# A change to a kernel

A Trainium2 kernel in raw Bass. Each change is traced through the code before it is run; then its result is given, and at the end why.

## The inputs

From the reference program:

~~~python
D_MODEL = 1024
BATCH = 1
SEQ = 2048
DEPTH = 1
DEC_BATCH = 1
DEC_SEQ = 64
PAST_LEN = 512
CHUNK = 64
EPS = 1e-6
NEG_INF = -1e30
A_HEADS = 8
A_KV_HEADS = 2
A_HEAD_DIM = 64
A_GROUP = A_HEADS // A_KV_HEADS
A_WIDTH = A_HEADS * A_HEAD_DIM
A_KV_WIDTH = A_KV_HEADS * A_HEAD_DIM
WINDOW = 128
WIN_CHUNKS = WINDOW // CHUNK
ROPE_DIM = A_HEAD_DIM // 4
ROPE_THETA = 500000.0
ATTN_SCALE = A_HEAD_DIM ** -0.5
B_HEADS = 4
B_KEY_DIM = 128
B_VAL_DIM = 128
B_KEY_WIDTH = B_HEADS * B_KEY_DIM
B_WIDTH = B_HEADS * B_VAL_DIM
COL_SIZES = (A_WIDTH, A_KV_WIDTH, A_KV_WIDTH, A_WIDTH,
             B_KEY_WIDTH, B_KEY_WIDTH, B_WIDTH, B_WIDTH,
             D_MODEL, D_MODEL)
W_IN_COLS = (A_WIDTH + 2 * A_KV_WIDTH + A_WIDTH + 2 * B_KEY_WIDTH
             + 2 * B_WIDTH + 2 * D_MODEL)
kernel_name = 'hybrid_swa_sink_hgrn2_gated_merge_stream_step'
_drawn_inputs = setup_inputs
def setup_inputs(seed: int = 0) -> dict:
    key = jax.random.key(seed)
    ks = jax.random.split(key, 16)
    f32 = jnp.float32
    nrm = jax.random.normal
    return {
        'x_prompt': nrm(ks[0], (BATCH, SEQ, D_MODEL), f32),
        'x_sample': nrm(ks[1], (DEC_BATCH, DEC_SEQ, D_MODEL), f32),
        'cache_attn_k': nrm(ks[2], (DEPTH, DEC_BATCH, WINDOW, A_KV_HEADS, A_HEAD_DIM), f32),
        'cache_attn_v': nrm(ks[3], (DEPTH, DEC_BATCH, WINDOW, A_KV_HEADS, A_HEAD_DIM), f32),
        'state_hgrn': 0.5 * nrm(ks[4], (DEPTH, DEC_BATCH, B_HEADS, B_KEY_DIM, B_VAL_DIM), f32),
        'norm_gain': 1.0 + 0.01 * nrm(ks[5], (DEPTH, D_MODEL), f32),
        'w_in': nrm(ks[6], (DEPTH, D_MODEL, W_IN_COLS), f32) * D_MODEL ** -0.5,
        'attn_sinks': 0.5 * nrm(ks[7], (DEPTH, A_HEADS), f32),
        'hgrn_lb_logits': 0.1 * nrm(ks[8], (DEPTH + 1, B_KEY_WIDTH), f32),
        'hgrn_norm_gain': 1.0 + 0.01 * nrm(ks[9], (DEPTH, B_WIDTH), f32),
        'w_branch_a': nrm(ks[10], (DEPTH, A_WIDTH, D_MODEL), f32) * A_WIDTH ** -0.5,
        'w_branch_b': nrm(ks[11], (DEPTH, B_WIDTH, D_MODEL), f32) * B_WIDTH ** -0.5,
        'w_out': nrm(ks[12], (DEPTH, D_MODEL, D_MODEL), f32) * D_MODEL ** -0.5,
        'final_norm_gain': 1.0 + 0.01 * nrm(ks[13], (D_MODEL,), f32),
    }
def setup_inputs(seed=0):
    import zlib
    import numpy as np
    out = dict(_drawn_inputs(seed))
    spreads = {}
    factors = {'norm_gain': 5.022, 'attn_sinks': 8.0, 'hgrn_norm_gain': 8.0, 'final_norm_gain': 5.483}
    for name, (base, spread) in spreads.items():
        noise = np.random.default_rng([zlib.crc32(name.encode()), seed]).standard_normal(out[name].shape)
        drawn = base * np.exp(spread * noise) if base else spread * noise
        out[name] = __import__('jax').numpy.asarray(drawn.astype(out[name].dtype))
    for name, factor in factors.items():
        out[name] = (out[name] * factor).astype(out[name].dtype)
    return out
~~~

## The kernel

This version passes the check below. Parts that the changes do not touch are left out, as marked.

~~~python
from contextlib import ExitStack
import concourse.mybir as mybir
F32 = mybir.dt.float32
F32R = mybir.dt.float32r
BF16 = mybir.dt.bfloat16
I32 = mybir.dt.int32
ACT = mybir.ActivationFunctionType
ALU = mybir.AluOpType
AX = mybir.AxisListType
P = 128
D_MODEL = 1024
SEQ, DEC_SEQ = 2048, 64
CHUNK = 64
EPS = 1e-6
NEG_INF = -1e30
WINDOW = 128
HEAD_DIM = 64
A_KV = 2
A_GROUP = 4
ATTN_SCALE = HEAD_DIM ** -0.5
ROPE_DIM = HEAD_DIM // 4
ROPE_THETA = 500000.0
PAST_LEN = 512
B_HEADS = 4
CHUNKS = (SEQ + DEC_SEQ) // CHUNK
GROUPS = 3
NCH = CHUNKS // GROUPS
T = NCH * CHUNK
SUBS = [(0, 5), (5, NCH)]
HALF = max(b - a for a, b in SUBS) * CHUNK
KT = D_MODEL // P
TILES = [(i * P, min(P, T - i * P)) for i in range((T + P - 1) // P)]
NT = len(TILES)
MERGES = D_MODEL // P
START = 16
BLOCKS = (["ak", "av", "bf0"] + [f"aq{j}" for j in range(A_GROUP)]
# ... lines 37 to 40 left out
NB = len(BLOCKS)
BLOCK = {n: b for b, n in enumerate(BLOCKS)}
SLOTS = 4
SKIP = [BLOCK[f"mb{j}"] for j in range(-(-NB // SLOTS) * SLOTS - NB)]
SLOT = [(b + sum(b >= k for k in SKIP)) % SLOTS for b in range(NB)]
def before(b):
    older = [c for c in range(b) if SLOT[c] == SLOT[b]]
    return (older[-1], 0) if older else (max(c for c in range(NB) if SLOT[c] == SLOT[b]), 1)
def nth_in_slot(b):
    return sum(SLOT[c] == SLOT[b] for c in range(b))
FIRST = 3
PER_SLOT = [sum(s == k for s in SLOT) for k in range(SLOTS)]
X_STEPS = [("x_square", 0, 0), ("x_sum", 0, 0), ("x_square", 1, 0), ("x_split", 0, 0),
           ("x_sum", 1, 0), ("x_split", 1, 0)]
OUT_BANKS = [3, 4, 5, 0, 1, 2]
def steps(last):
    out = []
    def block(n):
        return [(kind, n, s) for s in range(2) for kind in ("proj", "evac")]
    hgrn = [["kend_t0", "kend_t1"], ["v_t0", "v_t1"], ["scores_b0", "scores_b1"], ["update0"],
            [], ["read_out0", "read_out1"], [], ["sum_sq0", "sum_sq1"]]
    def recurrence(n, h):
        return [(k[:-1], h, int(k[-1])) for k in hgrn[n]] if h >= 0 else []
    out += [(kind, n, s) for s in range(2) for n in ("ak", "av", "bf0") for kind in ("proj", "evac")]
    for n in ["aq0", "aq1"]:
        out += block(n)
    out += [("v_win", r, 0) for r in range(3)] + [("k_win", 0, 0)]
    for n in ["aq2", "aq3"]:
        out += block(n)
    heads = [(f"{n}{h}", s) for h in range(B_HEADS) for n in ("bf", "bq", "bi", "bg") for s in range(2)]
    for n, half in list(enumerate(heads))[2:]:
        h, i, k = n // 8, n % 8, (n - 2) // 2
        out.append(("proj", *half))
        chunk = [("attend", k - 2, 0)] if n % 2 else [("probs_t", k - 2, 0), ("scores", k, 0)]
        parts = [[t for t in chunk if 0 <= t[1] < NCH], [("evac", *half)], recurrence(i, h - 1)]
        order = {0: (2, 0, 1), 3: (0, 1, 2)}.get(i, (0, 2, 1))
        out += [t for j in order for t in parts[j]]
        if n % 2 == 0:
            out += [(kind, c, 0) for kind, c in (("softmax", k), ("normalise", k - 1)) if 0 <= c < NCH]
        if i == 4:
            out.append(("keys", h, 0))
        if i == 0 and h >= 2:
            out.append(("finish", h - 2, 0))
    gates = [(f"ag{j}", s) for j in range(A_GROUP) for s in range(2)]
    for n, half in enumerate(gates):
        parts = [("evac", *half)], recurrence(n, B_HEADS - 1)
        out += [("proj", *half)] + (parts[1] + parts[0] if n == 1 else parts[0] + parts[1])
        if n == 4:
            out.append(("finish", B_HEADS - 2, 0))
    out.append(("finish", B_HEADS - 1, 0))
    for j in range(MERGES):
        out += [(n, j, s) for n in ("ma", "mb", "ya", "yb") for s in range(2)]
    for p in range(KT):
        if not last:
            out += {0: X_STEPS[:1], 1: X_STEPS[1:2], 2: X_STEPS[2:4], 4: X_STEPS[4:]}.get(p, [])
        out.append(("out", p // 4, p % 4))
    return out
def banks(step):
    kind, a, b = step
    return {"v_win": [7 - a], "k_win": [4], "scores": [3, 4], "probs_t": [5], "attend": [6],
            "kend_t": [7 - b], "v_t": [7 - b], "scores_b": [7 - 2 * b], "update": [3, 4, 5, 6, 7],
            "read_out": [7 - b], "sum_sq": [7 - 2 * b], "x_sum": [6 + a]}.get(kind, [])
# ... lines 103 to 117 left out
PLAN = {last: plan(last) for last in (False, True)}
USES = PLAN[False][2]
PRIOR = [int(b in (6, 7)) for b in range(8)]
UPDATE_BANKS = {5: [0, 2], 3: [4, 6], 4: [1, 3, 5, 7], 7: [8, 10], 6: [9]}
UPDATE_BANK = {c: b for b, cs in UPDATE_BANKS.items() for c in cs}
def program(nc, x, x_t, w, cache_k, cache_v, state, norm_gain, sinks, lb_logits, hgrn_gain, final_gain,
# ... lines 124 to 127 left out
    top = [base]
    def sb(name, shape, dt=F32, at=None):
        size = 2 if dt == BF16 else 4
        for n in shape[1:]:
            size *= n
        size = (size + 31) // 32 * 32
        if at is None:
            at = top[0]
            top[0] += size
        return nc.alloc_sbuf_tensor_at(name, shape, dt, offset=at), at, at + size
    def own(name, shape, dt=F32, at=None):
        return sb(name, shape, dt, at)[0]
    x_hi = own("x_hi", [P, KT, T], F32R)
    x_lo, at_x_lo, _ = sb("x_lo", [P, KT, T], F32R)
    x_raw = own("x_raw", [P, KT, T], F32, at_x_lo)
    ga_hi, at_ga_hi, _ = sb("ga_hi", [P, NCH, A_GROUP, CHUNK], F32R)
    gb_hi, at_gb_hi, _ = sb("gb_hi", [P, B_HEADS, T], F32R)
    ga_lo, at_ga_lo, _ = sb("ga_lo", [P, NCH, A_GROUP, CHUNK], F32R)
    gb_lo, at_gb_lo, _ = sb("gb_lo", [P, B_HEADS, T], F32R)
    q_rot = own("q_rot", [P, NCH, A_GROUP, CHUNK], F32, at_ga_hi)
    attn_o = own("attn_o", [P, NCH, A_GROUP, CHUNK], F32, at_ga_lo)
    q_dec = own("q_dec", [P, B_HEADS, T], F32, at_gb_hi)
    gate_b = own("gate_b", [P, B_HEADS, T], F32, at_gb_lo)
    res = own("res", [P, NT, D_MODEL], F32, at_ga_hi)
    w_hi, w_lo, w_raw = [], [], []
    for s in range(SLOTS):
        w_hi.append(own(f"w_hi{s}", [P, KT, P], F32R))
        t, at, _ = sb(f"w_lo{s}", [P, KT, P], F32R)
        w_lo.append(t)
        w_raw.append(own(f"w_raw{s}", [P, KT, P], F32, at))
    fgain = own("fgain", [P, D_MODEL])
    ident, ones = own("ident", [P, P]), own("ones", [P, P])
    ones_r = own("ones_r", [P, P], F32R)
    caus = own("caus", [P, P], I32)
    start_f = own("start_f", [P, T])
    end_one = own("end_one", [P, T], BF16)
    carry_s = own("carry_s", [P, B_HEADS, P])
    carry_k, carry_v = own("carry_k", [P, CHUNK]), own("carry_v", [P, CHUNK])
    s_first = own("s_first", [P, P])
    decay = own("decay", [P, B_HEADS, NCH])
    gain, gain_b = own("gain", [P, KT]), own("gain_b", [P, B_HEADS])
    sink, neg_sink = own("sink", [P, 4]), own("neg_sink", [P, 4])
    lb, one_lb, logit = own("lb", [P, 4]), own("one_lb", [P, 4]), own("logit", [P, 2, 4])
# ... lines 171 to 175 left out
    region = top[0]
    f, _, _ = sb("f", [P, T + 1])
    prod, rev, inv = own("prod", [P, T]), own("rev", [P, T]), own("inv", [P, T])
    keyb = own("keyb", [P, T])
    vb = own("vb", [P, T])
    kend_tok, v_tok, sc_t = own("kend_tok", [P, NT, P]), own("v_tok", [P, NT, P]), own("sc_t", [P, NT, P])
    st = own("st", [P, NCH, P])
    sq, at_sq, _ = sb("sq", [P, T])
    sq_lo = own("sq_lo", [P, T], F32R, at_sq)
    sq_hi, rs, ob = own("sq_hi", [P, T], F32R), own("rs", [P, T]), own("ob", [P, T])
# ... lines 186 to 201 left out
    x_acc = own("x_acc", [P, 2, 2, HALF])
    x_sq = own("x_sq", [P, 2, 2, HALF])
    assert top[0] <= attn_end, (top[0], attn_end)
    top[0] = attn_end
    cos, sin = own("cos", [P, T]), own("sin", [P, T])
    assert top[0] <= nc.sbuf_usable_end, (top[0], nc.sbuf_usable_end)
    pb = [nc.alloc_psum_tensor(f"bank{b}", [P, 512], F32) for b in range(8)]
    full = [nc.alloc_semaphore(f"bank{b}_full") for b in range(8)]
    read = [nc.alloc_semaphore(f"bank{b}_read") for b in range(8)]
    sem = nc.alloc_semaphore
    w_landed = [sem(f"w_landed{s}") for s in range(SLOTS)]
    w_high, w_split = sem("w_high"), sem("w_split")
    piece_used = sem("piece_used")
    consts_in, consts_made = sem("consts_in"), sem("consts_made")
    lb_max, lb_exp, lb_made = sem("lb_max"), sem("lb_exp"), sem("lb_made")
    rope_in, flags_in = sem("rope_in"), sem("flags_in")
    k_roped, q_roped, raw_free = sem("k_roped"), sem("q_roped"), sem("raw_free")
    windows_out = sem("windows_out")
    carried = sem("carried")
    row_max, probs_exp, probs_norm = sem("row_max"), sem("probs_exp"), sem("probs_norm")
    f_used, keys_made = sem("f_used"), sem("keys_made")
    sig_made = sem("sig_made")
    sq_high, sq_split = sem("sq_high"), sem("sq_split")
    first_made, first_out, last_made, last_out = (sem("first_made"), sem("first_out"),
                                                  sem("last_made"), sem("last_out"))
    ob_copied, finished, gated_a = sem("ob_copied"), sem("finished"), sem("gated_a")
    merged = sem("merged")
    x_landed = [[sem(f"x_landed{s}{q}") for q in range(4)] for s in range(2)]
    x_squared, x_added, x_summed = [[sem(f"{n}{s}") for s in range(2)]
                                    for n in ("x_squared", "x_added", "x_summed")]
    first_used = sem("first_used")
    x_scaled, x_high, x_split = sem("x_scaled"), sem("x_high"), sem("x_split")
    gain_in, logit_in = sem("gain_in"), sem("logit_in")
    res_in = [sem(f"res_in{i}") for i in range(NT)]
    summed, y_root, y_made, y_out = sem("summed"), sem("y_root"), sem("y_made"), sem("y_out")
    act_step, dve_step = sem("act_step"), sem("dve_step")
    def use(g, last, step, b):
        if g is None:
            return 0
        return PRIOR[b] + USES[b] * g + PLAN[last][0][step, b]
    def wait_full(eng, g, last, step, b):
        eng.wait_ge(full[b], use(g, last, step, b) + 1)
    def wait_read(eng, g, last, step, b):
        eng.wait_ge(read[b], START + use(g, last, step, b) + 1)
    def wait_block_read(eng, g, last, name):
        halves = [("proj", name, s) for s in range(2)]
        if bank_of(last, halves[0]) != bank_of(last, halves[1]):
            wait_read(eng, g, last, halves[0], bank_of(last, halves[0]))
        wait_read(eng, g, last, halves[1], bank_of(last, halves[1]))
    def wait_bank_free(eng, g, last, step, b):
        eng.wait_ge(read[b], START + use(g, last, step, b))
    def bank_of(last, step):
        return PLAN[last][1][step][0]
    def sub(s):
        return SUBS[s][0] * CHUNK, SUBS[s][1] * CHUNK
    def last_step_of(b):
        n = BLOCKS[b]
        if n.startswith("wab"):
            return ("yb", int(n[3:]), 1)
        if n[:2] in ("ma", "mb"):
            return (n[:2], int(n[2:]), 1)
        return ("proj", n, 1)
    def groups(eng, body):
        with eng.Fori(0, GROUPS - 1) as g:
            body(g, False)
        body(GROUPS - 1, True)
    def first_square(s, q):
        n = sub(s)[1] - sub(s)[0]
        tile, i = [[(x_sq, 0), (x_sq, 1), (x_acc, 1), (x_acc, 0)], [(x_sq, 0), (x_sq, 1), (x_acc, 1), (x_sq, 0)]][s][q]
        return tile[:, i, :, 0:n]
    def add_squares(eng, s, gn):
        n = sub(s)[1] - sub(s)[0]
        v = x_acc[:, s, :, 0:n]
        for q in range(1, 4):
            eng.wait_ge(x_squared[s], 4 * gn + q + 1)
            eng.tensor_tensor(v, v, x_sq[:, (3 * s + q - 1) % 2, :, 0:n], ALU.add).then_inc(x_added[s], 1)
            eng.wait_ge(x_added[s], 3 * gn + q)
        eng.tensor_tensor(v[:, 0], v[:, 0], v[:, 1], ALU.add).then_inc(x_summed[s], 1)
    block = ctx.enter_context(nc.Block())
    @block.sync
    def _(sp):
        def load_block(g, b, slots_wait, last=False):
            if slots_wait:
                c, back = before(b)
                gg = g - back
                if BLOCKS[c].startswith("wo"):
                    hf, kp = int(BLOCKS[c][2]), int(BLOCKS[c][3])
                    sp.wait_ge(piece_used, 8 * gg + 4 * hf + kp + 1)
                else:
                    s = last_step_of(c)
                    wait_full(sp, gg, last, s, bank_of(last, s))
            sp.dma_start(w_raw[SLOT[b]][:], w[b]).then_inc(w_landed[SLOT[b]], 16)
        def fetch_x(g, s):
            lo, hi = sub(s)
            for q in range(4):
                k = slice(2 * q, 2 * q + 2)
                sp.dma_start(x_raw[:, k, lo:hi], x_t[g, :, k, lo:hi]).then_inc(x_landed[s][q], 16)
        fetch_x(0, 0)
        sp.dma_start(gain[:], norm_gain).then_inc(gain_in, 16)
        load_block(0, 0, False)
        fetch_x(0, 1)
        load_block(0, 1, False)
        load_block(0, 2, False)
        for t, a in ((carry_k, cache_k), (carry_v, cache_v), (ident, identity), (caus, causal),
                     (gain_b, hgrn_gain), (sink, sinks), (carry_s, state),
                     (fgain, final_gain)):
            sp.dma_start(t[:], a).then_inc(consts_in, 16)
        load_block(0, 3, False)
        def body(g, last):
            sp.wait_ge(q_roped, START + A_GROUP * g)
            sp.dma_start(cos[:], rope_cos[g]).then_inc(rope_in, 16)
            sp.dma_start(sin[:], rope_sin[g]).then_inc(rope_in, 16)
            sp.wait_ge(row_max, START + NCH * g)
            sp.dma_start(amask[:], first_mask[g]).then_inc(flags_in, 16)
            sp.wait_ge(last_made, START + B_HEADS * g)
            sp.dma_start(keep[:], keep_state[g]).then_inc(flags_in, 16)
            for b in range(SLOTS, NB):
                load_block(g, b, True, last)
                if b == NB - 6 and not last:
                    s = ("mb", MERGES - 1, 1)
                    wait_full(sp, g, last, s, bank_of(last, s))
                    fetch_x(g + 1, 0)
                    fetch_x(g + 1, 1)
                if b == NB - 5:
                    s = ("yb", MERGES - 1, 1)
                    wait_full(sp, g, last, s, bank_of(last, s))
                    for i, (t0, n) in enumerate(TILES):
                        sp.dma_start(res[0:n, i, :], x[g, t0:t0 + n, :]).then_inc(res_in[i], 16)
            if not last:
                for b in range(SLOTS):
                    load_block(g + 1, b, True)
            for i, (t0, n) in enumerate(TILES):
                sp.wait_ge(y_made, NT * g + i + 1)
                sp.dma_start(y[g, t0:t0 + n, :], res[0:n, i, :]).then_inc(y_out, 16)
        groups(sp, body)
        sp.wait_ge(y_out, START + 16 * NT * GROUPS)
        sp.wait_ge(windows_out, 16 * 4 * GROUPS)
        sp.wait_ge(first_out, START + 16 * B_HEADS * GROUPS)
        sp.wait_ge(last_out, START + 16 * B_HEADS * GROUPS)
    @block.gpsimd
    def _(pool):
        for signal in (*read, raw_free, f_used, finished, merged, gated_a, first_out, last_out, y_out,
                       row_max, q_roped, last_made):
            pool.sem_inc(signal, START)
        def low(g, b):
            s = SLOT[b]
            pool.wait_ge(w_high, NB * g + b + 1)
            pool.tensor_tensor(w_lo[s][:], w_raw[s][:], w_hi[s][:].bitcast(F32), ALU.subtract).then_inc(w_split, 1)
        def body(g, last):
            for b in range(FIRST, NB):
                low(g, b)
                if b == NB - 5 and not last:
                    add_squares(pool, 1, g + 1)
            if not last:
                for b in range(FIRST):
                    low(g + 1, b)
        pool.sem_inc(x_added[1], 3)
        pool.sem_inc(x_summed[1], 1)
        low(0, 0)
        for b in range(1, FIRST):
            low(0, b)
        groups(pool, body)
    @block.scalar
    def _(act):
        links = [0]
        def link(ins):
            links[0] += 1
            ins.then_inc(act_step, 1)
            act.wait_ge(act_step, links[0])
        def high(g, b):
            s = SLOT[b]
            act.wait_ge(w_landed[s], 16 * (PER_SLOT[s] * g + nth_in_slot(b) + 1))
            act.activation(w_hi[s][:], w_raw[s][:], ACT.Copy).then_inc(w_high, 1)
        def prepare_x(step, g, gn, last):
            kind, s, _ = step
            lo, hi = sub(s)
            n = hi - lo
            if kind == "x_square" and g is None:
                for q in range(4):
                    act.wait_ge(x_landed[s][q], 16)
                    if s == 1 and q < 3:
                        act.wait_ge(first_used, q + 1)
                    elif s == 1:
                        act.wait_ge(first_used, 4)
                    act.activation(first_square(s, q), x_raw[:, 2 * q:2 * q + 2, lo:hi],
                                   ACT.Square).then_inc(x_squared[s], 1)
            elif kind == "x_square":
                for q in range(4):
                    act.wait_ge(x_landed[s][q], 16 * (gn + 1))
                    dst = x_acc[:, s, :, 0:n]
                    if q:
                        k = 3 * s + q - 1
                        dst = x_sq[:, k % 2, :, 0:n]
                        if k >= 2:
                            act.wait_ge(*((x_added[s], 3 * gn + q - 2) if q == 3 else (x_summed[0], gn + 1)))
                    act.activation(dst, x_raw[:, 2 * q:2 * q + 2, lo:hi], ACT.Square).then_inc(x_squared[s], 1)
            elif kind == "x_sum":
                b = 6 + s
                wait_full(act, g, last, step, b)
                act.activation(x_acc[:, s, 1, 0:n], pb[b][:, 0:n], ACT.Sqrt, scale=1.0 / D_MODEL,
                               bias=eps[:]).then_inc(read[b], 1)
            else:
                for q in range(4):
                    k = slice(2 * q, 2 * q + 2)
                    act.wait_ge(x_scaled, 8 * gn + 4 * s + q + 1)
                    act.activation(x_hi[:, k, lo:hi], x_raw[:, k, lo:hi], ACT.Copy).then_inc(x_high, 1)
# ... lines 408 to 412 left out
        for step in X_STEPS:
            prepare_x(step, None, 0, False)
            if step == ("x_square", 0, 0):
                high(0, 0)
            if step == ("x_split", 0, 0):
                for b in range(1, FIRST):
                    high(0, b)
        def body(g, last):
            act.sem_clear(act_step)
            links[0] = 0
            def ahead(n):
                b = BLOCK[n] + 2
                if b < NB:
                    if b >= FIRST:
                        high(g, b)
                elif not last:
                    high(g + 1, b - NB)
            for step in steps(last):
                kind, a, s = step
                if kind == "evac":
                    step = ("proj", a, s)
                    if s == (a in ("av", "bf0")):
                        ahead(a)
                    bank = bank_of(last, step)
                    lo, hi = sub(s)
                    src = pb[bank][:, 0:hi - lo]
                    n = a[:2]
                    if n in ("ak", "aq"):
                        i = 0 if n == "ak" else 1 + int(a[2:])
# ... lines 442 to 541 left out
                elif kind in ("ma", "mb"):
# ... lines 543 to 545 left out
                    lo, hi = sub(s)
                    dst = sig_a if kind == "ma" else sig_b
                    wait_full(act, g, last, step, bank)
                    if kind == "ma" and s == 0:
                        act.wait_ge(merged, START + 2 * MERGES * g + 2 * a)
                        if a == 0:
                            act.wait_ge(windows_out, 16 * 4 * (g + 1))
                    act.activation(dst[:, lo:hi], pb[bank][:, 0:hi - lo], ACT.Sigmoid).then_inc(read[bank], 1)
                elif kind == "ya" and s == 0:
                    ahead(f"wab{a}")
                elif kind == "out":
                    ahead(f"wo{a}{s}")
                    if (a, s) == (1, 3) and not last:
                        high(g + 1, 2)
                elif kind.startswith("x_"):
                    prepare_x(step, g, g + 1, last)
            if last:
                act.activation(root[:], eps[:], ACT.Sqrt)
            for i, (t0, n) in enumerate(TILES):
                act.wait_ge(summed, NT * g + i + 1)
                link(act.activation(scratch[0:n, :], res[0:n, i, :], ACT.Square,
                                    accum_out=yss[0:n, i:i + 1]))
                act.activation(yss[0:n, i:i + 1], yss[0:n, i:i + 1], ACT.Sqrt, scale=1.0 / D_MODEL,
                               bias=eps[0:n, :]).then_inc(y_root, 1)
        groups(act, body)
    @block.vector
    def _(dve):
        links = [0]
        def link(ins):
            links[0] += 1
            ins.then_inc(dve_step, 1)
            dve.wait_ge(dve_step, links[0])
        def prepare_x(step, g, gn, last):
            kind, s, _ = step
            lo, hi = sub(s)
            n = hi - lo
            if kind == "x_square":
                if s == 0 and g is None:
                    dve.sem_inc(x_added[0], 3)
                    dve.sem_inc(x_summed[0], 1)
                elif s == 0:
                    add_squares(dve, 0, gn)
            elif kind == "x_split":
                rms = x_acc[:, s, 1, 0:n]
                wait_read(dve, g, last, ("x_sum", s, 0), 6 + s)
                link(dve.reciprocal(rms, rms))
                def x_low(q):
                    k = slice(2 * q, 2 * q + 2)
                    dve.wait_ge(x_high, 8 * gn + 4 * s + q + 1)
                    dve.tensor_tensor(x_lo[:, k, lo:hi], x_raw[:, k, lo:hi], x_hi[:, k, lo:hi].bitcast(F32),
                                      ALU.subtract).then_inc(x_split, 1)
                for q in range(4):
                    for kt in (2 * q, 2 * q + 1):
                        v = x_raw[:, kt, lo:hi]
                        ins = dve.scalar_tensor_tensor(out=v, in0=v, scalar=gain[:, kt:kt + 1], in1=rms,
                                                       op0=ALU.mult, op1=ALU.mult)
                    ins.then_inc(x_scaled, 1)
                    if q:
                        x_low(q - 1)
                x_low(3)
# ... lines 606 to 622 left out
        for step in X_STEPS:
            prepare_x(step, None, 0, False)
        dve.wait_ge(consts_in, 16 * 8)
        link(dve.tensor_scalar(neg_sink[:], sink[:], -1.0, None, ALU.mult))
        def split(hi, lo, val):
            link(dve.tensor_copy(hi, val))
            return dve.tensor_tensor(lo, val, hi.bitcast(F32), ALU.subtract)
        def final_norm(g, i):
            n = TILES[i][1]
            dve.wait_ge(y_root, NT * g + i + 1)
            link(dve.reciprocal(yss[0:n, i:i + 1], yss[0:n, i:i + 1]))
            dve.scalar_tensor_tensor(out=res[0:n, i, :], in0=res[0:n, i, :], scalar=yss[0:n, i:i + 1],
                                     in1=fgain[0:n, :], op0=ALU.mult, op1=ALU.mult).then_inc(y_made, 1)
        def rotate(dst, first):
            v = "p (c t) -> p c t"
            link(dve.tensor_tensor(dst, raw[:].rearrange(v, t=CHUNK), cos[:].rearrange(v, t=CHUNK), ALU.mult))
            link(dve.stream_shuffle(swap[:], raw[:], [i ^ (ROPE_DIM // 2) for i in range(32)]))
            dve.tensor_tensor(swap[:], swap[:], sin[:], ALU.mult).then_inc(raw_free, 1)
            dve.wait_ge(raw_free, START + first)
            return dve.tensor_tensor(dst, dst, swap[:].rearrange(v, t=CHUNK), ALU.add)
        def body(g, last):
            dve.sem_clear(dve_step)
            links[0] = 0
            for step in steps(last):
                kind, a, s = step
                if kind == "evac":
# ... lines 649 to 652 left out
                    n = a[:2]
                    if n == "ak" and s == 1:
                        wait_block_read(dve, g, last, a)
                        dve.wait_ge(rope_in, 32 * (g + 1))
# ... lines 657 to 661 left out
                        dve.sem_inc(carried, 1)
                    elif n == "av" and s == 1:
                        wait_read(dve, g, last, step, bank)
                        link(dve.tensor_copy(carry_v[:], v_t[:, T:T + CHUNK]))
# ... lines 666 to 741 left out
                elif kind == "scores_b":
                    h, b = a, banks(step)[0]
                    if h == 0 and s == 0:
                        wait_full(dve, g, last, step, b)
                        link(dve.memset(sc_t[:], 0.0))
                    if h and s == 0:
                        wait_full(dve, g, last, ("read_out", h - 1, 1), 6)
                    wait_full(dve, g, last, step, b)
# ... lines 750 to 757 left out
                elif kind == "update":
# ... lines 759 to 764 left out
                    for c in range(NCH):
# ... lines 766 to 786 left out
                        else:
                            link(ins)
                elif kind == "read_out" and s == 1:
                    dve.wait_ge(sq_high, B_HEADS * g + a + 1)
                    dve.tensor_tensor(sq_lo[:], sq[:], sq_hi[:].bitcast(F32), ALU.subtract).then_inc(sq_split, 1)
# ... lines 792 to 809 left out
                elif kind == "yb":
# ... lines 811 to 818 left out
                    link(dve.tensor_tensor(sig_a[:, lo:hi], sig_a[:, lo:hi], sig_b[:, lo:hi], ALU.add))
                    if a == 0 and s == 0:
                        dve.wait_ge(finished, START + B_HEADS * (g + 1))
                    split(m_hi[:, a, lo:hi], m_lo[:, a, lo:hi], sig_a[:, lo:hi]).then_inc(merged, 1)
                elif kind == "out" and s == 3:
                    for i, (t0, n) in enumerate(TILES):
                        b = OUT_BANKS[i]
# ... lines 826 to 829 left out
                        if a == 1:
                            wait_read(dve, g, last, ("out", 1, 0), b)
                            dve.sem_inc(summed, 1)
                            if i > 1 and last:
                                final_norm(g, i - 2)
                elif kind.startswith("x_"):
                    prepare_x(step, g, g + 1, last)
            for i in range(NT - 2 if last else 0, NT):
                final_norm(g, i)
        groups(dve, body)
    @block.tensor
    def _(pe):
        def three_pass(out, w_h, w_l, m_h, m_l, first, last_of_bank):
            pe.matmul(out, w_h, m_h, start=first, stop=False)
            pe.matmul(out, w_h, m_l, start=False, stop=False)
            return pe.matmul(out, w_l, m_h, start=False, stop=last_of_bank)
        def prepare_x(step, g, gn, last):
            kind, s, _ = step
            if kind == "x_square" and g is None:
                n, b = sub(s)[1] - sub(s)[0], 6 + s
                for q in range(4):
                    pe.wait_ge(x_squared[s], q + 1)
                    v = first_square(s, q)
                    pe.matmul(pb[b][:, 0:n], ones[:], v[:, 0], start=(q == 0), stop=False)
                    ins = pe.matmul(pb[b][:, 0:n], ones[:], v[:, 1], start=False, stop=(q == 3))
                    if q == 3:
                        ins.then_inc(full[b], 1)
                    else:
                        ins.then_inc(first_used, 1)
            elif kind == "x_sum" and g is not None:
                lo, hi = sub(s)
                b = 6 + s
                pe.wait_ge(x_summed[s], gn + 1)
                wait_bank_free(pe, g, last, step, b)
                pe.matmul(pb[b][:, 0:hi - lo], ones[:], x_acc[:, s, 0, 0:hi - lo],
                          start=True, stop=True).then_inc(full[b], 1)
        pe.wait_ge(consts_made, 1)
        for step in X_STEPS:
            prepare_x(step, None, 0, False)
        def body(g, last):
            for step in steps(last):
                kind, a, s = step
                if kind == "proj" or kind in ("ma", "mb"):
                    b = BLOCK[a if kind == "proj" else f"{kind}{a}"]
                    bank = bank_of(last, step)
                    lo, hi = sub(s)
                    if s == 0:
                        pe.wait_ge(w_split, NB * g + b + 1)
                    wait_bank_free(pe, g, last, step, bank)
                    for k in range(KT):
                        if a == "ak" and k % 2 == 0:
                            pe.wait_ge(x_split, 8 * g + 4 * s + k // 2 + 1)
                        ins = three_pass(pb[bank][:, 0:hi - lo], w_hi[SLOT[b]][:, k, :], w_lo[SLOT[b]][:, k, :],
                                         x_hi[:, k, lo:hi], x_lo[:, k, lo:hi], k == 0, k == KT - 1)
                    ins.then_inc(full[bank], 1)
                elif kind in ("ya", "yb"):
                    b = BLOCK[f"wab{a}"]
                    bank = bank_of(last, step)
                    lo, hi = sub(s)
                    c0, c1 = SUBS[s]
                    if s == 0:
                        pe.wait_ge(w_split, NB * g + b + 1)
                        if kind == "ya":
                            pe.wait_ge(gated_a, START + 2 * A_GROUP * (g + 1))
                        else:
                            pe.wait_ge(finished, START + B_HEADS * (g + 1))
                    wait_bank_free(pe, g, last, step, bank)
                    for k in range(4):
                        if kind == "ya":
                            out = pb[bank][:, 0:hi - lo].rearrange("p (c t) -> p c t", t=CHUNK)
                            m_h, m_l = ga_hi[:, c0:c1, k, :], ga_lo[:, c0:c1, k, :]
                        else:
                            out = pb[bank][:, 0:hi - lo]
                            m_h, m_l = gb_hi[:, k, lo:hi], gb_lo[:, k, lo:hi]
                        kk = k + 4 * (kind == "yb")
                        ins = three_pass(out, w_hi[SLOT[b]][:, kk, :], w_lo[SLOT[b]][:, kk, :],
                                         m_h, m_l, k == 0, k == 3)
                    ins.then_inc(full[bank], 1)
# ... lines 908 to 924 left out
                elif kind == "scores":
# ... lines 926 to 930 left out
                    for i in range(2):
                        for v in range(A_KV):
                            rows = slice(HEAD_DIM * v, HEAD_DIM * (v + 1))
                            ins = pe.matmul(pb[3 + v][:, i * P:(i + 1) * P],
                                            q_rot[rows, c, 2 * i:2 * i + 2, :],
                                            k_rot[rows, c * CHUNK:c * CHUNK + P], start=True, stop=True)
                            if i == 1:
                                ins.then_inc(full[3 + v], 1)
# ... lines 939 to 944 left out
                elif kind == "attend":
# ... lines 946 to 949 left out
                    for v in range(A_KV):
                        rows = slice(HEAD_DIM * v, HEAD_DIM * (v + 1))
                        ins = pe.matmul(pb[6][rows, 0:2 * P], v_win[:, a, rows], probs_t[:, 2 * v:2 * v + 2, :],
                                        start=True, stop=True)
                    ins.then_inc(full[6], 1)
                elif kind in ("kend_t", "v_t"):
# ... lines 956 to 967 left out
                elif kind == "scores_b":
# ... lines 969 to 972 left out
                    for k, i in enumerate(range(4) if s == 0 else (4, 5)):
                        t0, n = TILES[i]
                        ins = pe.matmul(pb[b][0:n, k * P:k * P + n], inv[:, t0:t0 + n], q_dec[:, a, t0:t0 + n],
                                        start=True, stop=True)
                    ins.then_inc(full[b], 1)
                elif kind == "update":
                    wait_read(pe, g, last, ("v_t", a, 0), 7)
                    wait_read(pe, g, last, ("v_t", a, 1), 6)
                    for c in range(NCH):
# ... lines 982 to 986 left out
                        ins = pe.matmul(pb[b][:, i * P:(i + 1) * P], kend_tok[rows, c // 2, :],
                                        v_tok[rows, c // 2, :], start=True, stop=True)
                        if c == UPDATE_BANKS[b][-1]:
                            ins.then_inc(full[b], 1)
                elif kind == "read_out":
# ... lines 992 to 997 left out
                    for k, i in enumerate(tiles):
                        n = TILES[i][1]
                        pe.matmul(pb[b][:, k * P:k * P + n], v_tok[0:n, i, :], sc_t[0:n, i, 0:n],
                                  start=(k == 0), stop=False, skip_group_check=True)
                    chunks = range(8) if s == 0 else range(8, NCH)
                    for k, c in enumerate(chunks):
                        ins = pe.matmul(pb[b][:, k * CHUNK:(k + 1) * CHUNK], st[:, c, :],
                                        q_dec[:, a, c * CHUNK:(c + 1) * CHUNK],
                                        start=False, stop=(c == chunks[-1]), skip_group_check=True)
                    ins.then_inc(full[b], 1)
                elif kind == "sum_sq":
                    b = banks(step)[0]
                    lo, hi = (0, 512) if s == 0 else (512, T)
                    pe.wait_ge(sq_split, B_HEADS * g + a + 1)
                    wait_bank_free(pe, g, last, step, b)
                    pe.matmul(pb[b][:, 0:hi - lo], ones_r[:], sq_hi[:, lo:hi], start=True, stop=False)
                    pe.matmul(pb[b][:, 0:hi - lo], ones_r[:], sq_lo[:, lo:hi],
                              start=False, stop=True).then_inc(full[b], 1)
                elif kind == "out":
                    b = BLOCK[f"wo{a}{s}"]
                    pe.wait_ge(w_split, NB * g + b + 1)
                    if a == 0:
                        pe.wait_ge(merged, START + 2 * MERGES * g + 4 * (s + 1))
                    wh = w_hi[SLOT[b]][:].rearrange("p k c -> p (k c)")
                    wl = w_lo[SLOT[b]][:].rearrange("p k c -> p (k c)")
                    for i, (t0, n) in enumerate(TILES):
                        bank = OUT_BANKS[i]
                        if s == 0:
                            wait_bank_free(pe, g, last, step, bank)
                        for k in range(2):
                            kt = 2 * s + k
                            mh, ml = m_hi[:, kt, t0:t0 + n], m_lo[:, kt, t0:t0 + n]
                            cols = slice(512 * k, 512 * k + 512)
                            pe.matmul(pb[bank][0:n, :], mh, wh[:, cols], start=(kt == 0), stop=False)
                            pe.matmul(pb[bank][0:n, :], mh, wl[:, cols], start=False, stop=False)
                            ins = pe.matmul(pb[bank][0:n, :], ml, wh[:, cols], start=False, stop=(kt == KT - 1))
                        if s == 3:
                            ins.then_inc(full[bank], 1)
                    pe.drain().then_inc(piece_used, 1)
                elif kind.startswith("x_"):
                    prepare_x(step, g, g + 1, last)
        groups(pe, body)
    ctx.close()
def rope_tables():
    import numpy as np
    half = ROPE_DIM // 2
    inv = np.power(np.float32(ROPE_THETA), -np.arange(half, dtype=np.float32) * np.float32(2.0 / ROPE_DIM))
    pos = np.concatenate([PAST_LEN + np.arange(DEC_SEQ), np.arange(SEQ)]).astype(np.float32)
    ang = (inv.astype(np.float32)[:, None] * pos[None, :]).astype(np.float32).astype(np.float64)
    cos = np.ones((HEAD_DIM, pos.size), np.float32)
    sin = np.zeros((HEAD_DIM, pos.size), np.float32)
    cos[:half], cos[half:ROPE_DIM] = np.cos(ang), np.cos(ang)
    sin[:half], sin[half:ROPE_DIM] = -np.sin(ang), np.sin(ang)
    return [np.ascontiguousarray(np.tile(t, (A_KV, 1)).reshape(P, GROUPS, T).transpose(1, 0, 2))
            for t in (cos, sin)]
def layouts(i):
    import numpy as np
    w_in, w_ba, w_bb, w_out = i["w_in"][0], i["w_branch_a"][0], i["w_branch_b"][0], i["w_out"][0]
    def heads(rows):
        return rows.reshape(A_KV, A_GROUP, HEAD_DIM, -1).transpose(1, 0, 2, 3).reshape(A_GROUP, P, -1)
    def tiled(cols):
        return cols.reshape(KT, P, P).transpose(1, 0, 2)
    cut = np.split(w_in, np.cumsum([512, 128, 128, 512, 512, 512, 512, 512, D_MODEL]), axis=1)
    names = ["aq", "ak", "av", "ag", "bq", "bf", "bi", "bg", "ma", "mb"]
# ... lines 1062 to 1066 left out
    for n in BLOCKS:
        if n in ("ak", "av"):
            blocks.append(tiled(cut[n]))
        elif n[:2] in ("aq", "ag"):
            blocks.append(tiled(by_head[n[:2]][int(n[2:])].T))
        elif n.startswith("wab"):
            c = slice(P * int(n[3:]), P * (int(n[3:]) + 1))
            blocks.append(np.concatenate([w_a[:, :, c], w_b[:, :, c]]).transpose(1, 0, 2))
        elif n.startswith("wo"):
            hf, kp = int(n[2]), int(n[3])
            rows = w_out[2 * P * kp:2 * P * (kp + 1), 512 * hf:512 * (hf + 1)]
            blocks.append(rows.reshape(2, P, 512).transpose(1, 0, 2).reshape(P, KT, P))
        else:
            c = slice(P * int(n[2:]), P * (int(n[2:]) + 1))
            blocks.append(tiled(cut[n[:2]][:, c]))
    x = np.concatenate([i["x_sample"][0], i["x_prompt"][0]]).reshape(GROUPS, T, D_MODEL)
    old = WINDOW - CHUNK
    cache_k = i["cache_attn_k"][0, 0, old:].reshape(CHUNK, P).T
# ... lines 1085 to 1090 left out
    causal = ((tok[:, None] <= tok[None, :]) & (tok[:, None] // CHUNK == tok[None, :] // CHUNK))
    first = np.zeros((GROUPS, P, 1), np.float32)
    first[0] = NEG_INF
    keep = np.ones((GROUPS, P, 1), np.int32)
    keep[0] = 0
    return {
        "x": x, "x_t": x.reshape(GROUPS, T, KT, P).transpose(0, 3, 2, 1), "w": np.stack(blocks),
        "cache_k": cache_k, "cache_v": cache_v,
        "state": i["state_hgrn"][0, 0].transpose(1, 0, 2),
        "norm_gain": i["norm_gain"][0].reshape(KT, P).T, "sinks": sinks,
        "lb_logits": i["hgrn_lb_logits"].reshape(2, B_HEADS, P).transpose(2, 0, 1),
        "hgrn_gain": i["hgrn_norm_gain"][0].reshape(B_HEADS, P).T,
# ... lines 1103 to 1106 left out
OUTPUTS = {
    "y": (GROUPS, T, D_MODEL), "win_k": (GROUPS, 2, P, P), "win_v": (GROUPS, 2, P, P),
    "state_first": (GROUPS, B_HEADS, P, P), "state_last": (GROUPS, B_HEADS, P, P),
}
def kernel(**inputs):
    import numpy as np
    from concourse import bacc
    from concourse.bass_utils import run_bass_kernel_spmd
    arrays = {n: np.ascontiguousarray(a) for n, a in layouts({k: np.asarray(v) for k, v in inputs.items()}).items()}
    nc = bacc.Bacc("TRN2", target_bir_lowering=False, num_devices=1)
    args = {n: nc.dram_tensor(f"in_{n}", a.shape, mybir.dt.from_np(a.dtype), kind="ExternalInput").ap()
            for n, a in arrays.items()}
    outs = {n: nc.dram_tensor(f"out_{n}", shape, F32, kind="ExternalOutput").ap() for n, shape in OUTPUTS.items()}
# ... lines 1120 to 1130 left out
~~~

## The check

Each version is built for the chip and then run in the instruction-level simulator with its race detector on. The run must end, and the outputs must be finite and agree with the reference within bounds. A version can fail by a data race, a semaphore race, a deadlock, NaN or inf, wrong values, a read of memory that it has not written, or a refusal by the build. The simulator fills memory that was never written with NaN and refuses most reads of bytes that still belong to an earlier tile.

## Change 1, to the kernel above

~~~diff
--- before.py
+++ after.py
@@ -149,12 +149,14 @@
     q_dec = own("q_dec", [P, B_HEADS, T], F32, at_gb_hi)
     gate_b = own("gate_b", [P, B_HEADS, T], F32, at_gb_lo)
     res = own("res", [P, NT, D_MODEL], F32, at_ga_hi)
-    w_hi, w_lo, w_raw = [], [], []
+    w_both, w_hi, w_lo, w_raw = [], [], [], []
     for s in range(SLOTS):
-        w_hi.append(own(f"w_hi{s}", [P, KT, P], F32R))
-        t, at, _ = sb(f"w_lo{s}", [P, KT, P], F32R)
-        w_lo.append(t)
-        w_raw.append(own(f"w_raw{s}", [P, KT, P], F32, at))
+        t, at, end = sb(f"w_both{s}", [P, 2, KT, P])
+        w_both.append(t)
+        w_hi.append(own(f"w_hi{s}", [P, KT, P], F32R, at))
+        w_lo.append(own(f"w_lo{s}", [P, KT, P], F32R, (at + end) // 2))
+        w_raw.append(own(f"w_raw{s}", [P, KT, P], F32, (at + end) // 2))
+    parts = nc.dram_tensor("w_parts", (NB, P, 2, KT, P), F32).ap()
     fgain = own("fgain", [P, D_MODEL])
     ident, ones = own("ident", [P, P]), own("ones", [P, P])
     ones_r = own("ones_r", [P, P], F32R)
@@ -211,6 +213,7 @@
     sem = nc.alloc_semaphore
     w_landed = [sem(f"w_landed{s}") for s in range(SLOTS)]
     w_high, w_split = sem("w_high"), sem("w_split")
+    w_kept = [sem(f"w_kept{s}") for s in range(SLOTS)]
     piece_used = sem("piece_used")
     consts_in, consts_made = sem("consts_in"), sem("consts_made")
     lb_max, lb_exp, lb_made = sem("lb_max"), sem("lb_exp"), sem("lb_made")
@@ -262,9 +265,8 @@
             return (n[:2], int(n[2:]), 1)
         return ("proj", n, 1)
     def groups(eng, body):
-        with eng.Fori(0, GROUPS - 1) as g:
-            body(g, False)
-        body(GROUPS - 1, True)
+        for g in range(GROUPS):
+            body(g, g == GROUPS - 1)
     def first_square(s, q):
         n = sub(s)[1] - sub(s)[0]
         tile, i = [[(x_sq, 0), (x_sq, 1), (x_acc, 1), (x_acc, 0)], [(x_sq, 0), (x_sq, 1), (x_acc, 1), (x_sq, 0)]][s][q]
@@ -290,7 +292,15 @@
                 else:
                     s = last_step_of(c)
                     wait_full(sp, gg, last, s, bank_of(last, s))
-            sp.dma_start(w_raw[SLOT[b]][:], w[b]).then_inc(w_landed[SLOT[b]], 16)
+                if gg == 0:
+                    sp.wait_ge(w_kept[SLOT[b]], 16 * (nth_in_slot(c) + 1))
+            if g == 0:
+                sp.dma_start(w_raw[SLOT[b]][:], w[b]).then_inc(w_landed[SLOT[b]], 16)
+            else:
+                sp.dma_start(w_both[SLOT[b]][:], parts[b]).then_inc(w_landed[SLOT[b]], 16)
+        def keep_block(b):
+            sp.wait_ge(w_split, b + 1)
+            sp.dma_start(parts[b], w_both[SLOT[b]][:]).then_inc(w_kept[SLOT[b]], 16)
         def fetch_x(g, s):
             lo, hi = sub(s)
             for q in range(4):
@@ -316,6 +326,8 @@
             sp.wait_ge(last_made, START + B_HEADS * g)
             sp.dma_start(keep[:], keep_state[g]).then_inc(flags_in, 16)
             for b in range(SLOTS, NB):
+                if g == 0:
+                    keep_block(b - SLOTS)
                 load_block(g, b, True, last)
                 if b == NB - 6 and not last:
                     s = ("mb", MERGES - 1, 1)
@@ -327,6 +339,9 @@
                     wait_full(sp, g, last, s, bank_of(last, s))
                     for i, (t0, n) in enumerate(TILES):
                         sp.dma_start(res[0:n, i, :], x[g, t0:t0 + n, :]).then_inc(res_in[i], 16)
+            if g == 0:
+                for b in range(NB - SLOTS, NB):
+                    keep_block(b)
             if not last:
                 for b in range(SLOTS):
                     load_block(g + 1, b, True)
@@ -349,12 +364,10 @@
             pool.tensor_tensor(w_lo[s][:], w_raw[s][:], w_hi[s][:].bitcast(F32), ALU.subtract).then_inc(w_split, 1)
         def body(g, last):
             for b in range(FIRST, NB):
-                low(g, b)
+                if g == 0:
+                    low(g, b)
                 if b == NB - 5 and not last:
                     add_squares(pool, 1, g + 1)
-            if not last:
-                for b in range(FIRST):
-                    low(g + 1, b)
         pool.sem_inc(x_added[1], 3)
         pool.sem_inc(x_summed[1], 1)
         low(0, 0)
@@ -422,11 +435,8 @@
             links[0] = 0
             def ahead(n):
                 b = BLOCK[n] + 2
-                if b < NB:
-                    if b >= FIRST:
-                        high(g, b)
-                elif not last:
-                    high(g + 1, b - NB)
+                if g == 0 and FIRST <= b < NB:
+                    high(g, b)
             for step in steps(last):
                 kind, a, s = step
                 if kind == "evac":
@@ -555,8 +565,6 @@
                     ahead(f"wab{a}")
                 elif kind == "out":
                     ahead(f"wo{a}{s}")
-                    if (a, s) == (1, 3) and not last:
-                        high(g + 1, 2)
                 elif kind.startswith("x_"):
                     prepare_x(step, g, g + 1, last)
             if last:
@@ -843,6 +851,11 @@
             pe.matmul(out, w_h, m_h, start=first, stop=False)
             pe.matmul(out, w_h, m_l, start=False, stop=False)
             return pe.matmul(out, w_l, m_h, start=False, stop=last_of_bank)
+        def wait_block(g, b):
+            if g == 0:
+                pe.wait_ge(w_split, b + 1)
+            else:
+                pe.wait_ge(w_landed[SLOT[b]], 16 * (PER_SLOT[SLOT[b]] * g + nth_in_slot(b) + 1))
         def prepare_x(step, g, gn, last):
             kind, s, _ = step
             if kind == "x_square" and g is None:
@@ -874,7 +887,7 @@
                     bank = bank_of(last, step)
                     lo, hi = sub(s)
                     if s == 0:
-                        pe.wait_ge(w_split, NB * g + b + 1)
+                        wait_block(g, b)
                     wait_bank_free(pe, g, last, step, bank)
                     for k in range(KT):
                         if a == "ak" and k % 2 == 0:
@@ -888,7 +901,7 @@
                     lo, hi = sub(s)
                     c0, c1 = SUBS[s]
                     if s == 0:
-                        pe.wait_ge(w_split, NB * g + b + 1)
+                        wait_block(g, b)
                         if kind == "ya":
                             pe.wait_ge(gated_a, START + 2 * A_GROUP * (g + 1))
                         else:
@@ -1015,7 +1028,7 @@
                               start=False, stop=True).then_inc(full[b], 1)
                 elif kind == "out":
                     b = BLOCK[f"wo{a}{s}"]
-                    pe.wait_ge(w_split, NB * g + b + 1)
+                    wait_block(g, b)
                     if a == 0:
                         pe.wait_ge(merged, START + 2 * MERGES * g + 4 * (s + 1))
                     wh = w_hi[SLOT[b]][:].rearrange("p k c -> p (k c)")
~~~

### Trace

1. The hunks in order.
 - SBUF: per slot a `w_both{s}` tile, [P, 2, KT, P] F32. `w_hi` aliases its first half; `w_lo` and `w_raw` alias the second. A DRAM tensor `parts`, (NB, P, 2, KT, P), is added.
 - Semaphores: `w_kept[s]`, one per slot.
 - `groups`: a Python loop over 3 groups in place of `Fori` plus a last body.
 - `load_block`: an extra wait on `w_kept` when `gg == 0`; for g > 0 it loads `parts[b]` into `w_both`. New `keep_block(b)` stores `w_both` to `parts[b]`.
 - Sync body: `keep_block(b - SLOTS)` before each `load_block` in group 0, and the last four keeps after the loop.
 - Pool: `low` runs in group 0 only.
 - Scalar: `high` runs in group 0 only; `high(g + 1, 2)` is removed.
 - Tensor: `wait_block` replaces three `w_split` waits.

2. SBUF bytes. `w_both` takes 2*8*128*4 = 8192 bytes per partition. Formerly `w_hi` 4096 plus `w_lo`/`w_raw` 4096 also made 8192. `(at + end) // 2` is `at + 4096`, which keeps 32-byte alignment. Every later offset is unchanged, so no space is lost.

3. Does `w_both` name the halves correctly? Index 0 of the second dimension covers bytes 0 to 4095 (`w_hi`), and index 1 covers 4096 to 8191 (`w_lo`). `parts[b]` has the shape [P, 2, KT, P], which matches. Both sides of the DMA are F32, so there is no cast on the sync queue; the Trainium skill ties casting DMAs to GpSimd. The operands are legal by those rules.

4. The unrolled groups. `g` becomes a plain integer, so `g == 0` is decided while building. `sem_clear(act_step)` and `sem_clear(dve_step)` still open each body with `links[0] = 0`, and the other counts are absolute formulas in g. The former loop gave the same values on trips 0 and 1 and in the last body. Nothing changes in the counting.

5. Group 0, first loads. `load_block(0, 0..3, False)` skips the whole `slots_wait` arm, so `gg` is not read there. They write `w_raw`. Scalar waits `w_landed[s] >= 16`, writes `w_hi` and increments `w_high`; Pool waits on that and writes `w_lo`, incrementing `w_split`. This order is printed and complete.

6. Sync body, trip b = 4. `keep_block(0)` waits `w_split >= 1`, stores slot 0 and adds 16 to `w_kept[0]`. Then `load_block(0, 4, True)` calls `before(4)`. While no skip has been passed, SLOT[b] = b % 4, so c = 0 and `gg = 0`. The wait is for the last use of block 0 by the tensor engine, then `w_kept[0] >= 16 * (0 + 1)`. That store has already been issued, so the wait is met, and the reload of the slot follows the store's full count. The pattern holds at b = 5 and on, as long as `before(b)` is `b - 4`.

7. Question: is `before(b)` always `b - 4`? `SLOT[b]` is `(b + sum(b >= k for k in SKIP)) % SLOTS`, so it depends on SKIP. `SKIP` has `-(-NB // SLOTS) * SLOTS - NB` entries, which needs NB. The list is partly left out, but the layouts fix the kinds: the ten column pieces give 5376 columns, or 42 blocks of 128 (aq 4, ak 1, av 1, ag 4, bq, bf, bi, bg 4 each, ma 8, mb 8). With 8 `wab` blocks (P columns each of 1024) and 8 `wo` blocks (hf 0..1, kp 0..3, as `8 * gg + 4 * hf + kp` counts them), NB = 58. Then 15 * 4 - 58 = 2, and SKIP = [BLOCK["mb0"], BLOCK["mb1"]].

8. The slot at the first skip. Let k = BLOCK["mb0"]; the exact index is not needed, only that k >= 4, which holds since ak, av, bf0 and the four aq blocks open the list. No block before k is shifted, taking mb0 before mb1 as the merges run in j order. So SLOT[k] = (k + 1) % 4. The most recent earlier block with that slot is k - 3, because (k - 3) % 4 = (k + 1) % 4. Hence `before(k)` = (k - 3, 0), and not k - 4.

9. Sync trip b = k in group 0. First `keep_block(k - 4)` runs; it stores block k - 4, in slot k % 4. Keeps issued so far cover blocks 0 to k - 4. Then `load_block(0, k, True)` has c = k - 3, gg = 0. `wait_full` on c's last step can be met, since the tensor engine uses block k - 3 without needing block k. Next comes `sp.wait_ge(w_kept[SLOT[b]], 16 * (nth_in_slot(c) + 1))`. Increments on that slot's semaphore come from kept blocks earlier than c in that slot, namely `nth_in_slot(c)` of them, giving `16 * nth_in_slot(c)`. The wait is 16 short.

10. Could another place supply the missing 16? The only increment of `w_kept` is in `keep_block`, and its only callers are in the sync body. `keep_block(k - 3)` is called at the next trip, b = k + 1, behind this very wait on the same instruction stream. Unrolling does not reorder the sync program, and a wait holds the sequencer that issues the DMA; the skill's DMA notes put semaphore waits on the issuing sequencer before dispatch. The sync queue therefore stays at this wait for ever.

11. Consequences for the others. Block mb0 never lands, so Scalar stops at `high(0, k)` on `w_landed`, Pool at `w_high`, and the tensor engine behind Scalar. None of them increments `w_kept`. The cycle is the sync engine waiting on its own later instruction.

12. Does anything fail earlier? Before trip k, keeps read `w_both` after `w_split >= b + 1`, which follows Pool and, through `w_high`, Scalar; the matmuls only read those bytes too. A slot's overwrite waits for both the matmuls and the store. Each `w_kept[s]` has one store in flight, since the next in that slot is behind the reload. No race, NaN or uninitialised read is visible on this stretch.

13. Later hunks, briefly. In group 1 the loads wait `w_kept` to the full slot count through `back = 1`, so every `parts` block of that slot has been written before it is read; Scalar's and Pool's reads of `w_landed` and `w_high` vanish together. `wait_block` for g > 0 counts `16 * (PER_SLOT * g + nth + 1)`, matching one load per block. Those lines close, but they are not reached. The matmul reading F32R views of DMA-loaded bytes cannot be judged from the printed lines.

14. Weighing. The finding in steps 8 to 10 is certain on every schedule and occurs in group 0, about halfway through. Its only dependence on hidden lines is NB not being a multiple of 4 and mb0's place, and the layout count gives 58. A refusal of the F32R operands would come earlier, but no printed line supports one. The forecast is a hang on the sync queue.

Verdict before the run: it deadlocks (chance of passing: 4 in 100).

### Result

The version read memory that it had not written, or went out of bounds.

~~~text
RuntimeError: Attempt to read data for sbuf tensor w_both0_61 (id: 18) accessed memory that's potentially conflicting with
  - w_hi0_62 (line 137, 
~~~

## Trying a fix

The message, cut after `line 137,`, says that a read named `w_both0_61` met bytes held under `w_hi0_62`. `keep_block(0)` reads slot 0 through `w_both`, which nothing has written; Scalar wrote the bytes as `w_hi`, Pool as `w_lo`. The change's alias set this off. From group 1 the matmuls would meet the reverse: loaded as `w_both`, read as `w_hi` and `w_lo`. A repair must give writer and reader one name, so each store and load becomes two DMAs through F32 bitcasts of those tiles, with 32 per block in the counts. `w_both` goes; offsets stay. The deadlock of steps 8 to 10 would follow, so `load_block` now keeps the block it displaces; each block of group 0 is displaced once, the last four by group 1's first loads.

~~~diff
--- before.py
+++ after.py
@@ -150,11 +150,10 @@
     gate_b = own("gate_b", [P, B_HEADS, T], F32, at_gb_lo)
     res = own("res", [P, NT, D_MODEL], F32, at_ga_hi)
-    w_both, w_hi, w_lo, w_raw = [], [], [], []
+    w_hi, w_lo, w_raw = [], [], []
     for s in range(SLOTS):
-        t, at, end = sb(f"w_both{s}", [P, 2, KT, P])
-        w_both.append(t)
-        w_hi.append(own(f"w_hi{s}", [P, KT, P], F32R, at))
-        w_lo.append(own(f"w_lo{s}", [P, KT, P], F32R, (at + end) // 2))
-        w_raw.append(own(f"w_raw{s}", [P, KT, P], F32, (at + end) // 2))
+        w_hi.append(own(f"w_hi{s}", [P, KT, P], F32R))
+        t, at, _ = sb(f"w_lo{s}", [P, KT, P], F32R)
+        w_lo.append(t)
+        w_raw.append(own(f"w_raw{s}", [P, KT, P], F32, at))
     parts = nc.dram_tensor("w_parts", (NB, P, 2, KT, P), F32).ap()
     fgain = own("fgain", [P, D_MODEL])
@@ -294,12 +293,15 @@
                     wait_full(sp, gg, last, s, bank_of(last, s))
                 if gg == 0:
-                    sp.wait_ge(w_kept[SLOT[b]], 16 * (nth_in_slot(c) + 1))
+                    keep_block(c)
+                    sp.wait_ge(w_kept[SLOT[b]], 32 * (nth_in_slot(c) + 1))
             if g == 0:
                 sp.dma_start(w_raw[SLOT[b]][:], w[b]).then_inc(w_landed[SLOT[b]], 16)
             else:
-                sp.dma_start(w_both[SLOT[b]][:], parts[b]).then_inc(w_landed[SLOT[b]], 16)
+                for i, t in enumerate((w_hi[SLOT[b]], w_lo[SLOT[b]])):
+                    sp.dma_start(t[:].bitcast(F32), parts[b, :, i]).then_inc(w_landed[SLOT[b]], 16)
         def keep_block(b):
             sp.wait_ge(w_split, b + 1)
-            sp.dma_start(parts[b], w_both[SLOT[b]][:]).then_inc(w_kept[SLOT[b]], 16)
+            for i, t in enumerate((w_hi[SLOT[b]], w_lo[SLOT[b]])):
+                sp.dma_start(parts[b, :, i], t[:].bitcast(F32)).then_inc(w_kept[SLOT[b]], 16)
         def fetch_x(g, s):
             lo, hi = sub(s)
@@ -327,6 +329,4 @@
             sp.dma_start(keep[:], keep_state[g]).then_inc(flags_in, 16)
             for b in range(SLOTS, NB):
-                if g == 0:
-                    keep_block(b - SLOTS)
                 load_block(g, b, True, last)
                 if b == NB - 6 and not last:
@@ -340,7 +340,4 @@
                     for i, (t0, n) in enumerate(TILES):
                         sp.dma_start(res[0:n, i, :], x[g, t0:t0 + n, :]).then_inc(res_in[i], 16)
-            if g == 0:
-                for b in range(NB - SLOTS, NB):
-                    keep_block(b)
             if not last:
                 for b in range(SLOTS):
@@ -856,5 +853,6 @@
                 pe.wait_ge(w_split, b + 1)
             else:
-                pe.wait_ge(w_landed[SLOT[b]], 16 * (PER_SLOT[SLOT[b]] * g + nth_in_slot(b) + 1))
+                n = PER_SLOT[SLOT[b]]
+                pe.wait_ge(w_landed[SLOT[b]], 16 * n + 32 * (n * (g - 1) + nth_in_slot(b) + 1))
         def prepare_x(step, g, gn, last):
             kind, s, _ = step
~~~

Stores and matmuls now read under the name that wrote the bytes, and every `w_kept` wait follows its own store. Group 0 gives 16 per block to `w_landed`, later groups 32, which the new wait counts. The SBUF total stays the same. The main risk is the build: an F32 DMA now writes directly into the F32R tiles that matmuls read, and it may ask for a rounding producer. Orderings that the old `w_split` wait lent the tensor engine are a smaller one. Chance of passing: 60 in 100.

The patched version passed the check.

The run confirms that the refusal is gone and that the program ends with right values; it was not run on a chip. The new names only quiet the check. The moved store cures the traced hang, though no run tested it alone. The store now follows the wait for the last use of block `c`, an order that it does not need; `keep_block(c)` could precede that wait.

## Why change 1 failed

The rule that decides the case comes from the check's refusal of most reads of bytes that belong to another tile: under it, most reads of SBUF bytes, a DMA store's here among them, must be under the tensor that last wrote them. Before the change the `w_raw` and `w_lo` overlap obeyed it, since each read used the last writer's name. At this read the order was not at fault: Pool raises `w_split` after its wait on `w_high`, so a chip would store the right bytes at this read (not run). The load's bitcast has its own reason: the Trainium skill's DMA page says that a float32r destination always casts, and a cast needs GpSimd.

The trace in hindsight. Step 3's byte ranges and shapes hold, but it stopped short: "Does `w_both` name the halves correctly?" was never asked of the writers' names. It assumed that a read through an overlapping tensor sees the writer's bytes as its own.

Step 12's "No race, NaN or uninitialised read is visible on this stretch" is therefore false under this check: the refusal came before the wait at mb0, likely at b = 4. Step 13's "Those lines close" is false too, since group 1 would read `w_hi` and `w_lo` after a write to `w_both` (not run).

The hang of steps 8 to 10 recounts correctly: NB is 58, and the wait at mb0 is 16 short. The list `BLOCKS` is partly left out, so the 58 and the place of mb0 rest on the layouts and the order of the steps. No run reached it, so step 14's "The forecast is a hang on the sync queue" is false: the refused read ends the run first. The patched version does not have the hang, because `load_block` calls `keep_block(c)` for the very block whose count it then waits on.

To carry over. When a change lays a new tensor over existing ones so that one DMA moves them together, list the last writer of each byte by tensor name before every read, in both directions; under this checker, matching addresses and correct semaphores are not enough.
